# A change to a kernel

A Trainium2 kernel in raw Bass. Each change is traced through the code before it is run; then its result is given, and at the end why.

## The inputs

From the reference program:

~~~python
D_MODEL = 1024
BATCH = 1
SEQ = 512
DEPTH = 1
N_META = 16
GRID_W = 64
Q_BLOCK = 128
ROPE_THETA = 10000.0
MLA_HEADS = 4
Q_LORA = 256
KV_LORA = 128
NOPE_DIM = 128
ROPE_DIM = 64
V_DIM = 128
QK_DIM = NOPE_DIM + ROPE_DIM
GQA_HEADS = 4
GQA_KV_HEADS = 2
GQA_DIM = 128
AXIAL_HALF = GQA_DIM // 2
MLA_WIDTH = MLA_HEADS * V_DIM
GQA_WIDTH = GQA_HEADS * GQA_DIM
MIX_WIDTH = MLA_WIDTH + GQA_WIDTH
IN_SPLITS = (Q_LORA, KV_LORA, ROPE_DIM, GQA_HEADS * GQA_DIM, GQA_KV_HEADS * GQA_DIM, GQA_KV_HEADS * GQA_DIM)
IN_COLS = sum(IN_SPLITS)
IN_OFFSETS = tuple(int(o) for o in np.cumsum(IN_SPLITS)[:-1])
N_EXPERTS = 32
TOP_K = 4
D_FF = D_MODEL
SWIGLU_LIMIT = 7.0
SWIGLU_ALPHA = 1.702
RMS_EPS = 1e-6
LN_EPS = 1e-5
DEEPNORM_ALPHA = (2.0 * DEPTH) ** 0.25
DEEPNORM_BETA = (8.0 * DEPTH) ** -0.25
CHUNK = 64
N_PREV_CHUNKS = 8
BAND = (N_PREV_CHUNKS + 1) * CHUNK
HEAD_DIM = 64
H_A = 8
H_B = 4
V_DIM_B = 2 * HEAD_DIM
W_A = H_A * HEAD_DIM
QK_B = H_B * 2 * HEAD_DIM
REL_CLIP = 128
def setup_inputs(seed=0):
    out = dict(first_inputs(seed))
    for name, value in second_inputs(seed + 1).items():
        if name != "x":
            out[name + "_2"] = value
    return out
def setup_inputs(seed=0):
    import zlib
    import numpy as np
    out = dict(_drawn_inputs(seed))
    spreads = {}
    factors = {'b_router': 3.862,
     'b_gate_up': 8.0,
     'b_down': 5.836,
     'b_gate_2': 6.491,
     'rel_bias_2': 3.876,
     'lambda_q1_2': 8.0,
     'lambda_k1_2': 8.0,
     'lambda_q2_2': 64.0,
     'lambda_k2_2': 51.616,
     'subln_g_2': 5.459,
     'ln1_b_2': 2.712,
     'ln2_b_2': 2.797}
    for name, (base, spread) in spreads.items():
        noise = np.random.default_rng([zlib.crc32(name.encode()), seed]).standard_normal(out[name].shape)
        drawn = base * np.exp(spread * noise) if base else spread * noise
        out[name] = __import__('jax').numpy.asarray(drawn.astype(out[name].dtype))
    for name, factor in factors.items():
        out[name] = (out[name] * factor).astype(out[name].dtype)
    return out
~~~

## The kernel

This version passes the check below. Parts that the changes do not touch are left out, as marked.

~~~python
import math
from contextlib import ExitStack
import concourse.bass as bass
from concourse import mybir
F32 = mybir.dt.float32
I32 = mybir.dt.int32
U32 = mybir.dt.uint32
F32R = mybir.dt.float32r
ALU = mybir.AluOpType
ACT = mybir.ActivationFunctionType
AX = mybir.AxisListType
P = 128
D = 1024
KD = D // P
S = 512
NT = S // P
META = 16
L = S + META
LH = L // 2
QLORA, KVLORA, ROPE, NOPE, VDIM = 256, 128, 64, 128, 128
# ... lines 21 to 25 left out
E, TOPK = 32, 4
T = 128
EMBED_ORDER = (4, 0, 1, 2, 3)
XTRA = (S * TOPK - E) // T
ITEMS = E + XTRA
LAST = E - 1
OVER = ITEMS + 1 - LAST
# ... lines 33 to 39 left out
SW = 4096
NW, NH = 3, 2
PIECES = 4
# ... lines 43 to 47 left out
DH = 64
# ... lines 49 to 54 left out
CHAINS = {
# ... lines 56 to 80 left out
    "max_dve": [("max", 32), ("maxa", 16), ("maxb", 16)],
    "probs_dve": [("pT_out", 64), ("pTa_out", 16), ("pTb_out", 16)],
    "inv_dve": [("inv", 32), ("inva", 16), ("b_inv", 16)],
# ... lines 84 to 94 stand in the diff
    "rope_pool": [("rope_done", 14), ("rope2_done", 8)],
}
for _t in range(4):
# ... lines 98 to 105 left out
def plan_block2():
    ff = [(kind, 4 * half + c) for half in range(2) for kind in ("ff1", "ff2") for c in range(4)]
    return ([("in", c) for c in (2, 0, 1, 3, 4, 5, 6, 7)] + [("a", 0), ("in", 8), ("in", 9), ("b", 0), ("out", 0), ("out", 1)] + ff)
def build(nc, A, out):
    ctx = ExitStack()
    with ctx:
        def sb(name, shape, dt=F32):
            return ctx.enter_context(nc.sbuf_tensor(name, shape, dt))
# ... lines 114 to 117 left out
        sem = Sems()
# ... lines 119 to 122 left out
        PS = ctx.enter_context(nc.psum_tensor("PS", [P, 8, 512], F32))
# ... lines 124 to 130 left out
        colc = sb("colc", [P, 16])
# ... lines 132 to 138 left out
        tl_i = sb("tl_i", [P, ITEMS + 1], I32)
        tl_c = sb("tl_c", [P, 1], I32)
        to_i = sb("to_i", [P, ITEMS + 1], I32)
        to_c = sb("to_c", [P, 1], I32)
        xs = sb("xs", [P, 720])
# ... lines 144 to 149 stand in the diff
                n *= x
            a = of[0:parts, at:at + n]
            if len(shape) == 2:
                a = a.rearrange("p (a b) -> p a b", a=shape[0])
            if len(shape) == 3:
                a = a.rearrange("p (a b c) -> p a b c", a=shape[0], b=shape[1])
            return a
        def part(at, *shape, parts=P):
            return v(at, *shape, parts=parts, of=act_parts)
        HN = v(0, 5, D)
# ... lines 160 to 164 left out
        kpe, kpe_all = v(10896, L, parts=ROPE), v(10896, L)
# ... lines 166 to 221 left out
        pad, pad_over = xs[:, 672:672 + LAST], xs[:, 672 + LAST:672 + LAST + OVER]
# ... lines 223 to 227 left out
        iotas = v(11776, P)
        GT = part(5120, NT, P, parts=3 * E)
        Gf3 = part(5744, NT, 3 * E)
        bd3 = part(3072, D, parts=3 * E)
        bd = v(4096, D, parts=3 * E)
        wr = v(11488, KD, E)
        br = v(11744, E)
# ... lines 235 to 242 stand in the diff
        sel = part(11312, P)
        slot_gate = v(11440, ITEMS + 1)
        ln2G, ln2B = v(8192, D), v(9216, D)
        places_last = part(10240, NT, P)
        place_of = small[:, 47:48]
        yhi, ylo = part(20480, D), part(21504, D)
        W1 = [ring[:, c * BW:(c + 1) * BW] for c in range(CH)]
        W1lo = [nc.alloc_sbuf_tensor_at(f"low{c}", [P, BW], F32R, offset=ring_at + 4 * BW * c)[:, :] for c in range(CH)]
        W1hi = [part(12288 + c * BW, BW) for c in range(CS)]
        XN = v(0, NT, D)
# ... lines 253 to 297 left out
        block = ctx.enter_context(nc.Block())
        def count_high(i, c, last=False):
# ... lines 300 to 308 left out
        def past(name, value):
            on, base = BASE.get(name, (name, 0))
            return sem[on], base + value
        def signal(name, by=1):
            given[name] = given.get(name, 0) + by
            return sem[BASE.get(name, (name, 0))[0]]
        def latest(name):
            return past(name, given[name])
# ... lines 317 to 323 left out
        def _(eng):
# ... lines 325 to 329 left out
            def mm(o, lhsT, rhs, first=True, last=True, **kw):
                return eng.matmul(o, lhsT, rhs, start=first, stop=last, **kw)
# ... lines 332 to 385 left out
            def partner(n):
                if n < 2:
                    eng.wait_ge(*past("z_raw", 6))
                    m, src, w = permG[0:ROPE, 0:ROPE], kpe[:, n * LH:(n + 1) * LH], LH
                else:
                    eng.wait_ge(*past("qr_raw", n - 1))
                    m, src, w = permG[0:ROPE, 0:ROPE], qrT[:, n - 2, :], S
# ... lines 393 to 530 left out
            def project(g, t):
                eng.wait_ge(*past("oT_out", NT * g + t + 1))
                rows = slice(t * P, (t + 1) * P)
                for hf in range(2):
                    n, cols = 8 * g + 2 * t + hf, slice(hf * 512, (hf + 1) * 512)
# ... lines 536 to 557 left out
            def take(b, name, value):
                eng.wait_ge(*free[b])
                free[b] = past(name, value)
# ... lines 561 to 580 left out
            def first_rows(hf):
                take(hf, "rows_out", hf + 1)
                for t in range(NT):
                    if hf == 0:
                        eng.wait_ge(*past("first_hot", 2 * t + 2))
# ... lines 586 to 605 left out
            for t in range(NT):
                eng.wait_ge(*past("list_hot", 2 * t + 2))
                eng.wait_ge(*past("token_hot", t + 1))
                for j in range(TOPK):
                    ins = mm(PS[:, 4, 0:2 * E], OHs[:, TOPK * t + j, :], listing[:, TOPK * t + j, :], t + j == 0,
                             t + j == NT + TOPK - 2)
            ins.then_inc(put("list_psum", 4), 1)
            def prefixes():
                eng.wait_ge(*past("extras", 1))
                take(5, "prefix_out", 2)
                mm(PS[:, 5, 0:E + 1], xc.to_broadcast([E, P]), triu[0:E, 0:E + 1])
                mm(PS[0:E, 5, 64:65], triu[0:E, 0:E], xc).then_inc(put("prefix_psum", 5), 1)
            def turn_gates():
                eng.wait_ge(*past("gates_split", 1))
                take(4, "gT_out", 1)
                for t in range(NT):
                    ins = eng.transpose(PS[0:3 * E, 4, t * P:(t + 1) * P], Gf3[:, t, :].bitcast(F32), ident)
# ... lines 623 to 629 stand in the diff
                for j in range(TOPK):
                    ins = mm(PS[:, 4, 0:2 * OVER], over_hot[t % 2][:, j, :], over_tok[t % 2][:, j, :],
                             j == 0, j == TOPK - 1)
# ... lines 633 to 639 left out
            def bf3(banks, lhs, c, kk, first, last, place=None, halves=range(2)):
# ... lines 641 to 643 left out
                for n in halves:
                    mm(PS[:, banks + n, :], lh, w[0][:, n, :], first, False)
                    mm(PS[:, banks + n, :], lh, w[1][:, n, :], False, False)
                for n in halves:
                    ins = mm(PS[:, banks + n, :], ll, w[0][:, n, :], False, last)
                return ins
            def base(n):
                t, hf = n // 2, n % 2
                if n == 0:
                    eng.wait_ge(*past("gT_out", 1))
                    eng.wait_ge(*past("bd_low", 1))
# ... lines 655 to 664 stand in the diff
                    eng.wait_ge(*free[b])
# ... lines 666 to 683 stand in the diff
                    if c == 3:
                        turn_gates()
                    if c >= 4:
                        base(2 * c - 8)
# ... lines 688 to 700 stand in the diff
                            k = 2 * (c % 4) + kk
                            ins = bf3(2 * hh, (xThi[:, k, :], xTlo[:, k, :]), c, kk, False, k == KD - 1)
                        ins.then_inc(sem["gate_up_used"], 1)
                        if isinstance(i, int) and i == 1 and c == 0:
                            extras_of()
                        if isinstance(i, int) and i > 2 and c == 6:
                            eng.wait_ge(sem["down_free"], i)
                            list_over(i - 3)
                eng.wait_ge(sem["rows_in"], 16 * i + 16)
                eng.wait_ge(sem["aT_low0"], i)
                eng.wait_ge(sem["aT_low1"], i)
                turn_rows()
# ... lines 713 to 716 left out
            def down(i):
                eng.wait_ge(sem["down_free"], i)
                for hh in range(2):
                    eng.wait_ge(sem[f"aT_low{hh}"], i)
                    for c in range(8 + 2 * hh, 10 + 2 * hh):
                        eng.wait_ge(sem["low"], count_high(i, c))
                        for kk in range(2):
                            j = 2 * (c % 2) + kk
                            ins = bf3(4, (aThi[:, hh, j * T:(j + 1) * T], aTlo[:, hh, j * T:(j + 1) * T]), c, kk,
                                      hh == 0 and j == 0, hh == 1 and j == 3)
                        ins.then_inc(sem["down_used"], 1)
                        if c == 10:
# ... lines 729 to 739 stand in the diff
                        k = 2 * (c % 4) + kk
                        ins = bf3(2 * hh, (xThi[:, k, :], xTlo[:, k, :]), c, kk, False, k == KD - 1,
                                  place_last("gate_up", c))
# ... lines 743 to 745 left out
                return bf3(4, (aThi[:, hh, j * T:(j + 1) * T], aTlo[:, hh, j * T:(j + 1) * T]), c, kk,
                           hh == 0 and j == 0, hh == 1 and j == 3, place_last(kind, c), **kw)
# ... lines 748 to 774 stand in the diff
                eng.wait_ge(sem[f"aT_low{(c - 8) // 2}"], final)
                eng.wait_ge(sem["low"], count_last(final, "before", c))
# ... lines 777 to 785 left out
            for c in (8, 9):
                eng.wait_ge(sem["low"], count_last(final, "down", c))
                for kk in range(2):
                    last_down(final, "down", c, kk)
# ... lines 790 to 793 left out
            for n in range(2):
                for c in (10, 11):
                    if n == 0:
                        eng.wait_ge(sem["low"], count_last(final, "down", c))
# ... lines 798 to 801 left out
            def sum_tile(t, n):
                b = SUM_BANKS[t] + n
                mm(PS[:, b, :], places_last[:, t, :], yhi[:, n * 512:(n + 1) * 512], True, False)
                mm(PS[:, b, :], places_last[:, t, :], ylo[:, n * 512:(n + 1) * 512], False, True).then_inc(
# ... lines 806 to 884 left out
            def scores_a(q):
# ... lines 886 to 890 left out
                for e in range(2):
                    rows = slice(DH * e, DH * (e + 1))
# ... lines 893 to 1041 left out
            for half in range(2):
# ... lines 1043 to 1048 left out
                first = cur[0]
# ... lines 1050 to 1075 left out
        def _(eng):
# ... lines 1077 to 1094 left out
            eng.dma_start(lnG, A["ln_emb_g"].rearrange("(o d) -> o d", o=1).to_broadcast([P, D])).then_inc(
                signal("ln0_gb", 16), 16)
            eng.dma_start(lnB, A["ln_emb_b"].rearrange("(o d) -> o d", o=1).to_broadcast([P, D])).then_inc(
# ... lines 1098 to 1101 left out
            eng.dma_start(v(22752, 2, L, parts=ROPE), A["c_rope_m"]).then_inc(signal("rope_in", 16), 16)
# ... lines 1103 to 1107 left out
            for at in range(0, P, 32):
                eng.dma_start(partner_rows[at:at + 32, :], gqa_rows[at ^ 32:(at ^ 32) + 32, :]).then_inc(
# ... lines 1110 to 1115 left out
            eng.dma_start(ln1G, A["ln1_g"].to_broadcast([P, D])).then_inc(signal("ln1_gb", 16), 16)
            eng.dma_start(ln1B, A["ln1_b"].to_broadcast([P, D])).then_inc(signal("ln1_gb", 16), 16)
            for m, name in enumerate(("q1", "k1", "q2", "k2")):
                eng.dma_start(lamv[:, m, :], A[f"lambda_{name}_2"].to_broadcast([P, DH])).then_inc(
# ... lines 1120 to 1124 left out
            eng.dma_start(br, A["b_router"].to_broadcast([P, E])).then_inc(signal("router_in", 16), 16)
# ... lines 1126 to 1131 left out
                    eng.wait_ge(sem["gate_up_used"], 8 * i + (c - 7))
                    load_chunk(e, c)
            def down_loads(i, e):
# ... lines 1135 to 1143 stand in the diff
            for c in range(8):
                eng.wait_ge(sem["gate_up_used"], 8 + (c - 7))
                load_chunk(1, c)
# ... lines 1147 to 1149 left out
            with eng.Fori(2, LAST) as i:
# ... lines 1151 to 1153 left out
            n_extra = eng.value_load(meta_i[0:1, 17:18], min_val=0, max_val=XTRA)
            with eng.Fori(0, XTRA) as o:
                with eng.If(o < n_extra):
                    e = eng.value_load(meta_i[0:1, bass.ds(o + 1, 1)], min_val=0, max_val=E - 1)
                    gate_up_loads(o + LAST, e)
                    e = eng.value_load(meta_i[0:1, bass.ds(o, 1)], min_val=0, max_val=E - 1)
                    down_loads(o + LAST, e)
# ... lines 1161 to 1170 left out
            src = {"in": lambda c: col(c),
# ... lines 1172 to 1178 left out
            for n, (kind, c) in enumerate(plan_block2()):
                if n < 2:
                    eng.wait_ge(sem["gate_up_used"], final * 8 + (2 * n + 2))
                if n == 2:
# ... lines 1183 to 1186 left out
                    eng.dma_start(ln2G, A["ln2_g"].to_broadcast([P, D])).then_inc(signal("ln2_gb", 16), 16)
                    eng.dma_start(ln2B, A["ln2_b"].to_broadcast([P, D])).then_inc(signal("ln2_gb", 16), 16)
# ... lines 1189 to 1214 left out
        def _(eng):
# ... lines 1216 to 1228 left out
            def centre(n):
                t = EMBED_ORDER[n]
                rows = P if t < NT else META
                eng.wait_ge(*past("ln0_scale", n + 1))
                A_(HN[0:rows, t, :], HN[0:rows, t, :], ACT.Identity, scale=rst[0:rows, t:t + 1],
                   bias=small[0:rows, 24 + t:25 + t]).then_inc(signal("ln0_out"), 1)
            for n, t in enumerate(EMBED_ORDER):
                rows = P if t < NT else META
# ... lines 1237 to 1242 left out
            for k in range(0, KD, 2):
                eng.wait_ge(*past("hT_psum", k + 1))
                A_(HT[:, k, 0:S], bank_of("hT_psum", k + 1), ACT.Identity, scale=embc[:, k:k + 1],
                   bias=embc[:, KD + k:KD + k + 1]).then_inc(signal("hT_act"), 1)
# ... lines 1247 to 1291 left out
            def probs(u):
# ... lines 1293 to 1297 left out
                A_(Pb[:, u % 2, :].rearrange("p (a k) -> p a k", a=2), PS[:, b - 1:b + 1, 0:LH], ACT.Exp,
                          bias=small[:, u % 2:u % 2 + 1], scale=sc, accum_out=small[:, 4 + u % 4:5 + u % 4]).then_inc(
# ... lines 1300 to 1312 left out
            def heads_std(g):
                A_(std[:, 4 * g:4 * g + 4], small[:, 16 + 4 * g:20 + 4 * g], ACT.Sqrt, scale=1.0 / 512,
                   bias=EPS_1).then_inc(signal("o_std"), 1)
# ... lines 1316 to 1347 left out
            def chunk_high(i, c, first=False, last=False):
# ... lines 1349 to 1357 left out
                A_(W1hi[c % CS], W1[c], ACT.Copy).then_inc(sem["high"], 1)
            def turned_tile(t):
                eng.wait_ge(*past("h1T_psum", 2 * t + 1))
                A_(H1T[:, 0:4, t * P:(t + 1) * P], four(bank_of("h1T_psum", 2 * t + 1)), ACT.Copy).then_inc(
                    signal("h1T_act"), 1)
                eng.wait_ge(*past("ln1_out", t + 1))
# ... lines 1364 to 1371 left out
            def gate_exp(t):
                eng.wait_ge(*past("tile_routed", 3 * t + 2))
                A_(gate[:, t, :], v8[:, t, 0:TOPK], ACT.Exp, bias=grec[:, t:t + 1],
                          accum_out=gsum[:, t:t + 1]).then_inc(signal("gate_exp"), 1)
            for c in (1, 2):
                chunk_high(0, c, first=True)
# ... lines 1378 to 1382 left out
            for t in range(NT):
                eng.wait_ge(*past("tile_routed", 3 * t + 3))
# ... lines 1385 to 1393 stand in the diff
                A_(xg[:, hf * 512:(hf + 1) * 512], bank_of("rows_psum", hf + 1), ACT.Copy).then_inc(
                    signal("rows_out"), 1)
            def rows_high(n):
                eng.wait_ge(sem["rows_turned"], n + 1)
                A_(xThi.rearrange("p k s -> p (k s)"), PS[:, 6:8, :].rearrange("p a b -> p (a b)"),
                   ACT.Copy).then_inc(sem["xT_high"], 1)
            eng.wait_ge(*past("count_psum", 1))
            A_(cntc, bank_of("count_psum", 1)[0:E, 0:1], ACT.Copy).then_inc(signal("count_out"), 1)
            rows_high(0)
            for c in range(4, CS):
                chunk_high(0, c, first=True)
            def sigmoid(i, hh, again=True):
                eng.wait_ge(sem["gate_up_used"], 8 * i + (4 * hh + 4))
                if again:
                    eng.wait_ge(sem[f"glu_act{hh}"], i)
                gate_up = PS[:, 2 * hh:2 * hh + 2, :].rearrange("s b (m e) -> s b m e", e=2)
                A_(sg[:, hh, :].rearrange("s (b m) -> s b m", b=2), gate_up[:, :, :, 0], ACT.Sigmoid,
                   scale=1.702).then_inc(sem[f"sig_done{hh}"], 1)
            def act_high(i, hh):
                eng.wait_ge(sem[f"act_turned{hh}"], i)
                A_(aThi[:, hh, :], PS[:, 6 + hh, :], ACT.Copy).then_inc(sem[f"aT_high{hh}"], 1)
            def take_product(i):
                eng.wait_ge(sem["down_used"], 4 * i)
                eng.wait_ge(sem["added"], 16 * i - 16)
                A_(yb, PS[:, 4:6, :].rearrange("p a b -> p (a b)"), ACT.Copy,
                   scale=slot_gate[:, bass.ds(i - 2, 1)]).then_inc(sem["down_free"], 1)
# ... lines 1420 to 1438 left out
            A_(prefix, bank_of("prefix_psum", 1)[:, 0:E + 1], ACT.Copy).then_inc(signal("prefix_out"), 1)
            A_(prec, bank_of("prefix_psum", 1)[0:E, 64:65], ACT.Copy).then_inc(signal("prefix_out"), 1)
# ... lines 1441 to 1443 left out
            A_(bd3, bd, ACT.Copy).then_inc(signal("bd_high"), 1)
            eng.wait_ge(*past("gated", 1))
# ... lines 1446 to 1499 left out
            def split_piece(n, m):
                cols = slice(m * SW // PIECES, (m + 1) * SW // PIECES)
# ... lines 1502 to 1517 left out
            for m in range(PIECES):
                cols = slice(m * SW // PIECES, (m + 1) * SW // PIECES)
# ... lines 1520 to 1585 left out
            def probs_b(u):
# ... lines 1587 to 1589 left out
                for m, e in enumerate((e1b, e2b)):
                    b = bank_of("sb_psum", 2 * u + m + 1)
                    A_(e[:, u % 2, 0:n], b[:, 0:n], ACT.Exp, scale=DH ** -0.5,
                              bias=small[:, 2 * (u % 2) + m:2 * (u % 2) + m + 1],
# ... lines 1594 to 1660 left out
            for t in range(NT):
                ln_std(4, t + 1, t)
                for hf in range(2):
                    cols = slice(hf * 512, (hf + 1) * 512)
# ... lines 1665 to 1668 left out
        def _(eng):
            ts, tt, stt = eng.tensor_scalar, eng.tensor_tensor, eng.scalar_tensor_tensor
# ... lines 1671 to 1705 left out
            def centring(n):
                t = EMBED_ORDER[n]
                rows = P if t < NT else META
# ... lines 1709 to 1822 left out
            def take_heads(g, t):
                n, rows = NT * g + t + 1, slice(t * P, (t + 1) * P)
# ... lines 1825 to 1913 left out
            def first_hot(t):
# ... lines 1915 to 1929 left out
            for t in range(NT):
                tt(picked[:, TOPK * t:TOPK * (t + 1), :], OH[:, TOPK * t:TOPK * (t + 1), :],
                   R2[:, t:t + 1, :].to_broadcast([P, TOPK, E]), ALU.mult).then_inc(signal("dve_step"), 1)
            eng.wait_ge(*latest("dve_step"))
            tt(gate, gate, grec.rearrange("p (t o) -> p t o", o=1).to_broadcast([P, NT, TOPK]), ALU.mult).then_inc(
                signal("dve_step"), 1)
            eng.tensor_reduce(rankp, picked, AX.X, ALU.add).then_inc(signal("dve_step"), 1)
            eng.wait_ge(*latest("dve_step"))
            for t in range(NT):
                tt(OHs[:, TOPK * t:TOPK * (t + 1), :], iotas.rearrange("p (o e) -> p o e", o=1).to_broadcast([P, TOPK, P]),
                   spread(rankp[:, TOPK * t:TOPK * (t + 1)], P), ALU.is_equal).then_inc(signal("list_hot"), 1)
                tt(listing[:, TOPK * t:TOPK * (t + 1), E:2 * E], OH[:, TOPK * t:TOPK * (t + 1), :],
                   spread(gate[:, t, :], E), ALU.mult).then_inc(signal("list_hot"), 1)
            def rows_low(n):
                eng.wait_ge(sem["xT_high"], n + 1)
                tt(xTlo.rearrange("p k s -> p (k s)"), PS[:, 6:8, :].rearrange("p a b -> p (a b)"),
                   xThi.rearrange("p k s -> p (k s)").bitcast(F32), ALU.subtract).then_inc(sem["xT_low"], 1)
            def base(n):
# ... lines 1948 to 1950 left out
                stt(x, x, ALPHA, bank_of("base_psum", n + 1), ALU.mult, ALU.add).then_inc(signal("based"), 1)
            def swiglu(i, hh, again=True):
                eng.wait_ge(sem[f"sig_done{hh}"], i + 1)
                gate_up = PS[:, 2 * hh:2 * hh + 2, :].rearrange("s b (m e) -> s b m e", e=2)
                ts(lb[:, hh, :].rearrange("s (b m) -> s b m", b=2), gate_up[:, :, :, 1], 8.0, -6.0, ALU.min,
                   ALU.max).then_inc(sem[f"lin_sat{hh}"], 1)
                if again:
                    eng.wait_ge(sem[f"act_turned{hh}"], i)
                tt(gb[:, hh, :].rearrange("s (b m) -> s b m", b=2), gate_up[:, :, :, 0],
                   sg[:, hh, :].rearrange("s (b m) -> s b m", b=2), ALU.mult).then_inc(sem[f"glu_act{hh}"], 1)
                eng.wait_ge(sem[f"glu_act{hh}"], i + 1)
                eng.wait_ge(sem[f"lin_sat{hh}"], i + 1)
                stt(gb[:, hh, :], gb[:, hh, :], GLU_TOP, lb[:, hh, :], ALU.min, ALU.mult).then_inc(
                    sem[f"a_ready{hh}"], 1)
            def act_low(i, hh):
                eng.wait_ge(sem[f"aT_high{hh}"], i)
                tt(aTlo[:, hh, :], PS[:, 6 + hh, :], aThi[:, hh, :].bitcast(F32), ALU.subtract).then_inc(
                    sem[f"aT_low{hh}"], 1)
            def list_items():
                listed = bank_of("list_psum", 1)
                ts(pad, listed[:, 0:LAST], 0.0, PAD1, ALU.is_equal, ALU.mult).then_inc(signal("dve_step"), 1)
                eng.wait_ge(*latest("dve_step"))
                stt(to_i[:, 0:LAST], listed[:, 0:LAST], -1.0, pad, ALU.add, ALU.add).then_inc(
                    signal("places_listed"), 1)
                eng.tensor_copy(slot_gate[:, 0:LAST], listed[:, E:E + LAST]).then_inc(signal("gates_listed"), 1)
            def name_over():
                eng.wait_ge(*past("extra_psum", 1))
                of = bank_of("extra_psum", 1)
                eng.tensor_copy(meta_i[0:1, 0:1], iotas[0:1, LAST - 1:LAST]).then_inc(signal("over_named"), 1)
# ... lines 1980 to 1985 stand in the diff
                of = bank_of("over_psum", t + 1)[:, 0:2 * OVER]
                eng.wait_ge(*past("over_psum", t + 1))
                if t == 0:
                    eng.tensor_copy(over_sum, of).then_inc(signal("over_added"), 1)
                else:
                    eng.wait_ge(*past("over_added", t))
                    tt(over_sum, of, over_sum, ALU.add).then_inc(signal("over_added"), 1)
            def list_over():
                cols = slice(LAST, ITEMS + 1)
                eng.wait_ge(*past("over_added", NT))
                ts(tl_i[:, cols], over_sum[:, 0:OVER], -1.0, 0.0, ALU.add, ALU.max).then_inc(signal("over_listed"), 1)
                ts(pad_over, over_sum[:, 0:OVER], 0.0, PAD1, ALU.is_equal, ALU.mult).then_inc(signal("dve_step"), 1)
                eng.wait_ge(*latest("dve_step"))
# ... lines 1999 to 2010 stand in the diff
                "p t k e -> p t e k"), AX.X, ALU.add).then_inc(signal("gated"), 1)
            eng.wait_ge(*past("list_psum", 1))
            ts(tl_i[:, 0:LAST], bank_of("list_psum", 1)[:, 0:LAST], -1.0, 0.0, ALU.add, ALU.max).then_inc(
                signal("tokens_listed"), 1)
# ... lines 2015 to 2047 left out
            tt(lamn, small[:, 45:46], small[:, 44:45], ALU.subtract).then_inc(signal("dve_step"), 1)
# ... lines 2049 to 2086 left out
            eng.tensor_copy(place_of, tl_c[:, :]).then_inc(signal("dve_step"), 1)
# ... lines 2088 to 2095 left out
            def split_piece(n, m):
                cols = slice(m * SW // PIECES, (m + 1) * SW // PIECES)
# ... lines 2098 to 2107 left out
            def low_product(n):
                eng.wait_ge(*past("y_hi", n + 1))
                cols = slice(n * 512, (n + 1) * 512)
# ... lines 2111 to 2116 left out
            for t in range(NT):
                eng.wait_ge(*past(f"sum{t}_in", 16))
                for n in range(2):
                    x = XN[:, t, n * 512:(n + 1) * 512]
                    at = (3 * n + t if t < 3 else 6 + n) + 1
# ... lines 2122 to 2142 left out
                eng.tensor_reduce(small[:, 32:34], e, AX.X, ALU.max).then_inc(signal("dve_step"), 1)
# ... lines 2144 to 2209 left out
            def heads_low(g, tiles=range(NT)):
                for t in tiles:
                    rows = o2_rows(t, g)
# ... lines 2213 to 2289 left out
        def _(eng):
# ... lines 2291 to 2339 left out
            eng.dma_start(hank.bitcast(I32), A["positions_2"].to_broadcast([P, S])).then_inc(signal("pos_in", 16), 16)
# ... lines 2341 to 2347 left out
            ts(S2, S2, ROUND, None, ALU.subtract).then_inc(signal("pool_step"), 1)
            eng.wait_ge(*latest("pool_step"))
            for part in TWO_PI_PARTS:
                ts(maskb, S2, -part, None, ALU.mult).then_inc(signal("pool_step"), 1)
# ... lines 2352 to 2356 left out
            eng.iota(iotas, [[1, P]], base=0, channel_multiplier=0, allow_small_or_imprecise_dtypes=True).then_inc(
# ... lines 2358 to 2361 left out
            eng.wait_ge(*latest("pool_step"))
            tt(C2, C2, C2, ALU.mult).then_inc(signal("pool_step"), 1)
# ... lines 2364 to 2379 stand in the diff
            eng.wait_ge(*latest("pool_step"))
            tt(xc, xt2[:, 0:1], xt2[:, 1:2], ALU.add).then_inc(signal("pool_step"), 1)
            eng.wait_ge(*latest("pool_step"))
            tt(xc, xc, xt2[:, 2:3], ALU.add).then_inc(signal("extras"), 1)
            for t in range(NT):
                eng.wait_ge(*past(f"h1_{t}_out", 16))
            eng.wait_ge(*past("tokens_listed", 1))
            def gather(n):
                eng.sem_inc(sem["pool_passed"], 1)
                eng.tensor_copy(tl_c[:, :], tl_i[:, bass.ds(n, 1)]).then_inc(sem["rows_named"], 1)
                eng.wait_ge(sem["rows_named"], n)
                eng.sem_inc(sem["pool_passed"], 1)
                eng.indirect_dma_start(out=xg, out_offset=None, in_=h1_d,
                                       in_offset=bass.IndirectOffsetOnAxis(ap=tl_c[:, 0:1], axis=0)
                                       ).then_inc(sem["rows_in"], 16)
            def next_rows(i):
                eng.wait_ge(sem["rows_turned"], i + 1)
# ... lines 2397 to 2404 stand in the diff
            def across(x):
                return x.rearrange("p (o e) -> p o e", o=1).to_broadcast([P, NT, E])
            def count_past():
# ... lines 2408 to 2411 left out
                ts(Fm[:, 0:16], iotas[0:E, 0:16], prec, None, ALU.is_ge).then_inc(signal("extra_of"), 1)
                ts(first_item, prefix[:, 0:E], float(LAST), None, ALU.add).then_inc(signal("pool_step"), 1)
                ts(last_at, prefix[:, E:E + 1], float(LAST), None, ALU.add).then_inc(signal("pool_step"), 1)
                eng.wait_ge(*latest("pool_step"))
                ts(first_item[:, LAST:E], first_item[:, LAST:E], last_at, -1.0, ALU.subtract, ALU.add).then_inc(
                    signal("pool_step"), 1)
                ts(beyond, R2, float(T), None, ALU.is_ge).then_inc(signal("pool_step"), 1)
                ts(more_past, R2, float(2 * T), None, ALU.is_ge).then_inc(signal("pool_step"), 1)
# ... lines 2420 to 2422 left out
                ts(more_past, R2, float(3 * T), None, ALU.is_ge).then_inc(signal("pool_step"), 1)
# ... lines 2424 to 2428 left out
                ts(more_past, tiles_past, -float(T), None, ALU.mult).then_inc(signal("pool_step"), 1)
                eng.wait_ge(*latest("pool_step"))
                tt(more_past, more_past, R2, ALU.add).then_inc(signal("pool_step"), 1)
                ts(beyond[:, :, 0:LAST], beyond[:, :, 0:LAST], -1.0, None, ALU.add).then_inc(signal("pool_step"), 1)
                ts(beyond[:, :, LAST:E], beyond[:, :, LAST:E], last_at, None, ALU.add).then_inc(signal("pool_step"), 1)
                eng.wait_ge(*latest("pool_step"))
            def pick(x, to):
# ... lines 2436 to 2446 left out
                tt(to.rearrange("p (k o) -> p k o", o=1), picked[:, :, 0:1], picked[:, :, 1:2], ALU.add).then_inc(
                    signal("pool_step"), 1)
                eng.wait_ge(*latest("pool_step"))
            def over_table(t):
# ... lines 2451 to 2453 left out
                for k in range(TOPK):
                    n = TOPK * t + k
                    ts(hot[:, k, :], iotas, slotf[:, n:n + 1], None, ALU.is_equal).then_inc(signal("pool_step"), 1)
# ... lines 2457 to 2522 left out
            def load_bias(pair):
                to, src = bias_of[pair % 2], A["c_bias"][2 * pair:2 * pair + 2].rearrange("h p s -> p h s")
                eng.dma_start(to[0:DH, :, 0:S - DH], src[0:DH, :, 0:S - DH]).then_inc(signal(f"bias{pair}_in", 16), 16)
                eng.dma_start(to[DH:P], src[DH:P]).then_inc(signal(f"bias{pair}_in", 16), 16)
            for to in bias_of:
                eng.memset(to[0:DH, :, S - DH:S], NEG).then_inc(signal("bias_masked"), 1)
# ... lines 2529 to 2554 left out
def constants():
# ... lines 2556 to 2562 left out
    part = i.copy()
    rot = i % 64 < 16
    part[rot] = (i[rot] // 64) * 64 + (i[rot] % 64 + 8) % 16
    mats[:, 2] = eye[part]
    mats[:, 3] = (i[:, None] < i[None, :]).astype(f)
    mats[:, 4] = 1.0
    cols = np.zeros((P, 16), f)
    cols[:, 0], cols[:, 1], cols[:, 2] = LN_EPS, RMS1, RMS2
    inv = f(500000.0) ** (-np.arange(0, 16, 2, dtype=f) / f(16))
    d = i % 64
    cols[rot, 3] = inv[d[rot] % 8]
    cols[rot, 4] = np.where(d[rot] < 8, -1.0, 1.0)
# ... lines 2575 to 2581 stand in the diff
    column = np.concatenate([x % 64, m])
    tabs = []
    for p in (pos, row, column):
# ... lines 2585 to 2588 left out
    return {"c_mats": mats, "c_cols": cols, "c_rope_m": np.ascontiguousarray(rope_m, f),
            "c_rope_g": np.ascontiguousarray(rope_g, f)}
def kernel(**inputs):
# ... lines 2592 to 2607 left out
    A = {name: nc.dram_tensor(name, a.shape, mybir.dt.from_np(a.dtype), kind="ExternalInput").ap()
# ... lines 2609 to 2613 left out
~~~

## The check

Each version is built for the chip and then run in the instruction-level simulator with its race detector on. The run must end, and the outputs must be finite and agree with the reference within bounds. A version can fail by a data race, a semaphore race, a deadlock, NaN or inf, wrong values, a read of memory that it has not written, or a refusal by the build. The simulator fills memory that was never written with NaN and refuses most reads of bytes that still belong to an earlier tile.

## Change 1, to the kernel above

~~~diff
--- before.py
+++ after.py
@@ -84,11 +84,11 @@
     "turned_gains": [("oT_out", 8), ("o2T_lo", 8)],
     "residual_dve": [("mix", 16), ("y_lo", 2), ("summed", 8), ("mix2", 8), ("ff_out", 16)],
     "routing_dve": [("lam_dot", 2), ("tile_routed", 3 * 4), ("based", 8)],
-    "lists_dve": [("first_hot", 8), ("list_hot", 8), ("bias_lo", 2), ("gated", 1), ("tokens_listed", 1), ("places_listed", 1),
-                  ("gates_listed", 1), ("over_named", 3), ("over_added", 4), ("over_listed", 3)],
-    "routing_pool": [("sel_made", 1), ("bias_one", 1), ("bias_padded", 1), ("extras", 1),
+    "lists_dve": [("first_hot", 8), ("list_hot", 8), ("bias_lo", 1), ("gated", 1), ("tokens_listed", 1), ("places_listed", 1),
+                  ("gates_listed", 1), ("over_named", 4), ("over_added", 4), ("over_listed", 3)],
+    "routing_pool": [("sel_made", 2), ("bias_one", 1), ("extras", 1),
                      ("gates_split", 1), ("bd_low", 1), ("extra_of", 1), ("over_made", 4)],
-    "lists_act": [("token_hot", 4), ("bias_hi", 2), ("bd_high", 1), ("gates_high", 2)],
+    "lists_act": [("token_hot", 4), ("bias_hi", 1), ("bd_high", 1), ("gates_high", 2)],
     "biased_dve": [("sa_biased", 16), ("sb_masked", 16)],
     "added": [("pos_in", 16)],
     "places_dve": [("placed", 4)],
@@ -144,6 +144,7 @@
         ident, permG, permB, triu, ones = (cm[:, i, :] for i in range(5))
         EPS_LN, EPS_1, EPS_2, INV, SGN = (colc[:, i:i + 1] for i in range(5))
         TOKID1, PAD1, PMOD = colc[:, 6:10], colc[:, 10:11], colc[:, 11:12]
+        IS_LOW, HIGH_SIGN, PMOD_B = colc[:, 12:13], colc[:, 13:14], colc[:, 14:15]
         def v(at, *shape, parts=P, of=act):
             n = 1
             for x in shape:
@@ -235,8 +236,9 @@
         gb, sg, lb = v(0, 2, 512), v(1024, 2, 512), v(2048, 2, 512)
         yb = v(3072, D)
         aThi, aTlo = part(4096, 2, 4 * T), part(5120, 2, 4 * T)
-        bias2 = part(6144, 2 * D)
-        bgu = v(0, 2 * D, parts=2 * E)
+        bias2 = part(6144, D)
+        bgu, bias_signed = v(0, D), v(1024, D)
+        sel_b, selall_b = part(7168, P), v(7296, ITEMS + 1)
         xThi, xTlo = part(8192, KD, T), part(9216, KD, T)
         xg = v(10240, D)
         selall = v(11264, ITEMS + 1)
@@ -623,7 +625,7 @@
                 ins.then_inc(put("gT_psum", 4), 1)
             def extras_of():
                 eng.wait_ge(*past("extra_of", 1))
-                take(5, "over_named", 3)
+                take(5, "over_named", 5)
                 mm(PS[:, 5, 0:XTRA + 2], ones[0:E, :], Fm[:, 0:XTRA + 2]).then_inc(put("extra_psum", 5), 1)
             def list_over(t):
                 eng.wait_ge(*past("over_made", t + 1))
@@ -655,10 +657,12 @@
                 b = 4 + n % 2
                 take(b, "based", n + 1)
                 mm(PS[:, b, :], GT[:, t, :], bd3[:, hf * 512:(hf + 1) * 512]).then_inc(put("base_psum", b), 1)
-            def bias(hh, first):
-                for n in range(2):
-                    cols = slice((2 * hh + n) * 512, (2 * hh + n + 1) * 512)
-                    ins = mm(PS[:, 2 * hh + n, :], sel, bias2[:, cols], first, not first)
+            def bias(block, late=False, more=False):
+                which = (sel, sel_b)[block]
+                for q in range(4):
+                    rows, first = slice(32 * q, 32 * q + 32), not (late and q < 2 or more)
+                    ins = mm(PS[:, q, :], which[rows, :], bias2[rows, block * 512:(block + 1) * 512], first,
+                             late and q < 2)
                 return ins
             def first_gate_up():
                 for b in range(4):
@@ -666,18 +670,14 @@
                 eng.wait_ge(sem["xT_low"], 1)
                 for c in range(8):
                     hh = c // 4
-                    if c == 4:
-                        eng.wait_ge(*past("bias_lo", 2))
-                        bias(1, True)
                     eng.wait_ge(sem["low"], count_high(0, c))
                     for kk in range(2):
                         k = 2 * (c % 4) + kk
                         ins = bf3(2 * hh, (xThi[:, k, :], xTlo[:, k, :]), c, kk, hh == 0 and k == 0, hh == 1 and k == KD - 1)
                     if c == 3:
-                        eng.wait_ge(sem["sel_ready"], 1)
+                        eng.wait_ge(sem["sel_ready"], 2)
                         eng.wait_ge(*past("bias_lo", 1))
-                        eng.wait_ge(*past("bias_padded", 1))
-                        ins = bias(0, False)
+                        ins = bias(0, late=True)
                     ins.then_inc(sem["gate_up_used"], 1)
                     if c == 0:
                         prefixes()
@@ -688,13 +688,15 @@
                         base(2 * c - 7)
                 eng.wait_ge(sem["rows_in"], 16)
                 turn_rows()
-            def gate_up(i):
+            def gate_up(i, blocks):
                 eng.wait_ge(sem["xT_low"], i + 1)
-                eng.wait_ge(sem["sel_ready"], i + 1)
+                eng.wait_ge(sem["sel_ready"], 2 * i + 2)
                 for hh in range(2):
                     eng.wait_ge(sem[f"lin_sat{hh}"], i)
                     eng.wait_ge(sem[f"glu_act{hh}"], i)
-                    bias(hh, True)
+                for n, block in enumerate(blocks):
+                    bias(block, more=n > 0)
+                for hh in range(2):
                     for c in range(4 * hh, 4 * hh + 4):
                         eng.wait_ge(sem["low"], count_high(i, c))
                         for kk in range(2):
@@ -729,11 +731,11 @@
                             turn_gated(i, 0)
                 turn_gated(i, 1)
             def last_gate_up(i, hh):
-                eng.wait_ge(sem[f"lin_sat{hh}"], i)
-                eng.wait_ge(sem[f"glu_act{hh}"], i)
-                for n in range(2):
-                    cols = slice((2 * hh + n) * 512, (2 * hh + n + 1) * 512)
-                    mm(PS[:, 2 * hh + n, :], sel, bias2[:, cols], True, False)
+                if hh == 0:
+                    for b in range(2):
+                        eng.wait_ge(sem[f"lin_sat{b}"], i)
+                        eng.wait_ge(sem[f"glu_act{b}"], i)
+                    bias(1)
                 for c in range(4 * hh, 4 * hh + 4):
                     eng.wait_ge(sem["low"], count_last(i, "gate_up", c))
                     for kk in range(2):
@@ -748,27 +750,28 @@
             first_gate_up()
             turn_gated(0, 0)
             turn_gated(0, 1)
-            gate_up(1)
+            gate_up(1, (0,))
             for b in (4, 5):
                 eng.wait_ge(*free[b])
             down(1)
             for i in range(2, NT + 3):
-                gate_up(i)
+                gate_up(i, (i // 16,))
                 if i > 2:
                     eng.wait_ge(*past("over_added", i - 2))
                 down(i)
-            with eng.Fori(NT + 3, LAST) as i:
-                gate_up(i)
-                down(i)
+            for first, last in ((NT + 3, 16), (16, LAST)):
+                with eng.Fori(first, last) as i:
+                    gate_up(i, (first // 16,))
+                    down(i)
             eng.wait_ge(sem["meta_ready"], 1)
             n_extra = eng.value_load(meta_i[0:1, 17:18], min_val=0, max_val=XTRA)
             with eng.Fori(0, XTRA) as o:
                 with eng.If(o < n_extra):
-                    gate_up(o + LAST)
+                    gate_up(o + LAST, (0, 1))
                     down(o + LAST)
             final = n_extra + LAST
             eng.wait_ge(sem["xT_low"], final + 1)
-            eng.wait_ge(sem["sel_ready"], final + 1)
+            eng.wait_ge(sem["sel_ready"], 2 * final + 2)
             last_gate_up(final, 0)
             eng.wait_ge(sem["down_free"], final)
             for c in range(8, CH):
@@ -1135,9 +1138,12 @@
                 for c in range(8, CH):
                     eng.wait_ge(sem["down_used"], 4 * i + (c - 11))
                     load_chunk(e, c)
-            eng.wait_ge(*past("ln1_out", 2))
-            for half in range(2):
-                eng.dma_start(bgu[half * E:(half + 1) * E, :], A["b_gate_up"][0]).then_inc(signal("bias_in", 16), 16)
+            eng.wait_ge(*past("ln1_out", 1))
+            for q in range(4):
+                src = A["b_gate_up"][0].rearrange("(b r) c -> r b c", r=16)[:, :, q * 512:(q + 1) * 512]
+                for at in (32 * q, 32 * q + 16):
+                    eng.dma_start(bgu[at:at + 16, :].rearrange("p (b c) -> p b c", b=2), src).then_inc(
+                        signal("bias_in", 16), 16)
             eng.wait_ge(*past("mix_psum", 16))
             for c in range(4, 10):
                 load_chunk(0, c)
@@ -1385,9 +1391,7 @@
                 A_(listing[:, TOPK * t:TOPK * (t + 1), 0:E], OH[:, TOPK * t:TOPK * (t + 1), :], ACT.Copy,
                    scale=TOKID1[:, t:t + 1]).then_inc(signal("token_hot"), 1)
             eng.wait_ge(*past("bias_one", 1))
-            for hh in range(2):
-                cols = slice(hh * D, (hh + 1) * D)
-                A_(bias2[0:2 * E, cols], bgu[:, cols], ACT.Copy).then_inc(signal("bias_hi"), 1)
+            A_(bias2, bgu, ACT.Copy).then_inc(signal("bias_hi"), 1)
             chunk_high(0, 3, first=True)
             for hf in range(2):
                 eng.wait_ge(*past("rows_psum", hf + 1))
@@ -1980,6 +1984,8 @@
                 ts(meta_i[0:1, 1:18], of[0:1, 0:17], float(LAST), None, ALU.min).then_inc(signal("over_named"), 1)
                 ts(selall[:, LAST:ITEMS], of[:, 0:XTRA + 1], float(LAST), PMOD, ALU.min, ALU.is_equal).then_inc(
                     signal("over_named"), 1)
+                ts(selall_b[:, LAST:ITEMS], of[:, 0:XTRA + 1], float(LAST), PMOD_B, ALU.min, ALU.is_equal).then_inc(
+                    signal("over_named"), 1)
                 eng.wait_ge(*latest("over_named"))
                 eng.sem_inc(sem["meta_ready"], 1)
             def add_over(t):
@@ -1999,12 +2005,11 @@
                 stt(to_i[:, cols], over_sum[:, 0:OVER], -1.0, pad_over, ALU.add, ALU.add).then_inc(
                     signal("over_listed"), 1)
                 eng.tensor_copy(slot_gate[:, cols], over_sum[:, OVER:2 * OVER]).then_inc(signal("over_listed"), 1)
-            for hh in range(2):
-                cols = slice(hh * D, (hh + 1) * D)
-                eng.wait_ge(*past("bias_hi", hh + 1))
-                eng.wait_ge(*past("bias_one", 1))
-                tt(bias2[0:E, cols], bgu[0:E, cols], bias2[0:E, cols].bitcast(F32), ALU.subtract).then_inc(
-                    signal("bias_lo"), 1)
+            eng.wait_ge(*past("bias_hi", 1))
+            eng.wait_ge(*past("bias_one", 1))
+            ts(bias_signed, bias2.bitcast(F32), HIGH_SIGN, None, ALU.mult).then_inc(signal("dve_step"), 1)
+            eng.wait_ge(*latest("dve_step"))
+            stt(bias2, bgu, IS_LOW, bias_signed, ALU.mult, ALU.add).then_inc(signal("bias_lo"), 1)
             rows_low(0)
             eng.wait_ge(*past("list_hot", 2 * NT))
             eng.tensor_reduce(Gf, listing.rearrange("p (t k) c -> p t k c", k=TOPK)[:, :, :, E:2 * E].rearrange(
@@ -2364,16 +2369,17 @@
             eng.wait_ge(*latest("pool_step"))
             ts(C2, C2, -2.0, 1.0, ALU.mult, ALU.add).then_inc(signal("angles_done"), 1)
             eng.wait_ge(*latest("angles_done"))
-            ts(selall[:, 0:LAST], iotas[:, 0:LAST], PMOD, None, ALU.is_equal).then_inc(signal("sel_made"), 1)
+            for x, rows in ((selall, PMOD), (selall_b, PMOD_B)):
+                ts(x[:, 0:LAST], iotas[:, 0:LAST], rows, None, ALU.is_equal).then_inc(signal("sel_made"), 1)
             eng.wait_ge(*latest("sel_made"))
-            eng.tensor_copy(sel, selall[:, 0:1].to_broadcast([P, P])).then_inc(sem["sel_ready"], 1)
-            eng.wait_ge(*past("bias_in", 32))
-            up = bgu.rearrange("e (m t) -> e m t", t=2)[:, :, 1]
+            for to, x in ((sel, selall), (sel_b, selall_b)):
+                eng.tensor_copy(to, x[:, 0:1].to_broadcast([P, P])).then_inc(sem["sel_ready"], 1)
+            eng.wait_ge(*past("bias_in", 128))
+            up = bgu.rearrange("p (m t) -> p m t", t=2)[:, :, 1]
             ts(up, up, 1.0, None, ALU.add).then_inc(signal("bias_one"), 1)
             eng.wait_ge(*latest("bias_one"))
             eng.wait_ge(*past("logits_psum", NT))
             eng.wait_ge(*past("first_hot", 2 * NT))
-            eng.memset(bias2[2 * E:P, :].bitcast(F32), 0.0).then_inc(signal("bias_padded"), 1)
             eng.wait_ge(*past("count_out", 1))
             for m in range(3):
                 ts(xt2[:, m:m + 1], cntc, float(T * (m + 1)), None, ALU.is_gt).then_inc(signal("pool_step"), 1)
@@ -2397,8 +2403,8 @@
                 gather(i + 1)
             def select(n):
                 eng.sem_inc(sem["pool_passed"], 1)
-                eng.tensor_copy(sel, selall[:, bass.ds(n, 1)].to_broadcast([P, P])).then_inc(
-                    sem["sel_ready"], 1)
+                for to, x in ((sel, selall), (sel_b, selall_b)):
+                    eng.tensor_copy(to, x[:, bass.ds(n, 1)].to_broadcast([P, P])).then_inc(sem["sel_ready"], 1)
             def pooled(ins, name="pool_step"):
                 ins.then_inc(signal(name), 1)
                 eng.wait_ge(*latest(name))
@@ -2575,7 +2581,10 @@
     for t in range(NT):
         cols[:, 6 + t] = t * P + i + 1
     cols[:, 10] = S + 1 + i
-    cols[:, 11] = i % E
+    cols[:, 11] = i % 16
+    cols[:, 12] = i % 32 // 16
+    cols[:, 13] = 1 - 2 * cols[:, 12]
+    cols[:, 14] = i % 16 + 16
     x, m = np.arange(S), np.arange(META)
     pos = np.concatenate([META + x, m])
     row = np.concatenate([x // 64, -np.ones(META, int)])
~~~

### Trace

1. Hunks in order.
 - CHAINS: `bias_lo` and `bias_hi` go 2→1, `over_named` 3→4, `sel_made` 1→2; `bias_padded` is gone.
 - Names: columns 12, 13 and 14 of `colc` become IS_LOW, HIGH_SIGN and PMOD_B.
 - Buffers: `bias2` shrinks to 6144..7168, `bgu` to 0..1024. New are `bias_signed` 1024..2048, `sel_b` 7168..7296 and `selall_b` 7296..7344.
 - PE `extras_of`: `take(5, "over_named", 3)` becomes 5.
 - PE `bias`: four 32-row matmuls into banks 0..3. `first_gate_up`, `gate_up`, `last_gate_up` and the loops follow it.
 - Loads: eight bias DMAs. ACT: one high copy. DVE: `over_named` gains one instruction, and the low part takes two.
 - Pool: both selectors are made, and the memset is gone. The constants gain columns.

2. Bias layout. Row p has q = p//32, low = (p%32)//16 and r = p%16. The source view `"(b r) c -> r b c"` with r=16 puts expert 16b+r in row r, columns 512b.. of quarter q. Block 0 selects `PMOD = i % 16` against experts 0..15. Block 1 selects `i % 16 + 16` against 16..31. For high rows the DVE computes bgu·0 + high, and for low rows bgu·1 − high, so the 32-row product gives high + low. `up` adds 1 to odd columns; every 512-column piece starts even, so the parity holds. Eight DMAs of 16 reach the 128 awaited. Whether the omitted part of CHAINS bounds `bias_in` cannot be read.

3. Flags in `bias`. With `late=True` and q<2, first = not True = False and last = True, which closes the groups in banks 0 and 1 after c==3. For q≥2, first is True and last False, so banks 2 and 3 start there and `bf3` for hh==1 continues them to k==7. With blocks (0, 1), the second call has more=True, so first=False everywhere and it accumulates. The row tiles start at partitions 0, 32, 64 and 96, which the Trainium skill's TensorE page lists as tile positions. Each bank gets one row tile, so no two different 32-row tiles meet in a bank.

4. Which block for which item? Item 1 uses (0,). Items 2..6 use `i // 16` = 0. Fori(7,16) uses 0, Fori(16,31) uses 16//16 = 1. Extra items use both blocks. The last item uses `bias(1)`. Is the last item always in block 1? Its column of `selall_b` comes from `min(of, LAST)`; if the entry past the extras resolves to 31, PMOD_B picks r = 15. The preset `meta_i` 0:1 is LAST−1+1 = 31 too, in keeping with expert 31 closing the sequence. Left as plausible, since part of the fill of `Fm` is omitted.

5. Selector counts. Setup gives `sel_ready` 2, and each `select` adds 2. Waits are 2 at item 0, `2 * i + 2` at item i and `2 * final + 2` at the end: 4 for i=1, 34 for i=16. These agree. The call sites of `select` are omitted; formerly `sel` was also read before the bf3 of the same item, so the release through `gate_up_used` comes no earlier than before for either buffer.

6. `bias_signed` shares 1024..2048 with `sg`. The first `sigmoid(0, 0)` waits for `gate_up_used` 4. The PE raises that after `past("bias_lo", 1)`, which the DVE signals on finishing its read of `bias_signed`. Closed. The ACT copy reads `bgu` and writes `bias2`; the DVE `stt` waits for its own `dve_step` before it reads `bias_signed`. Closed as well.

7. `sel_b` and `selall_b` are now written by the Pool after `angles_done`, in columns that `bias2` formerly owned. The removed memset sat behind `logits_psum` and `first_hot`. Does an older buffer live in 7168..7344 at the earlier time? The definitions at lines 160–221 are left out, so this is an open risk and not a finding.

8. Bank 5 and `over_named`. How many increments does `name_over` make? There are four: `meta_i[0:1, 0:1]`, `meta_i[0:1, 1:18]`, `selall` and `selall_b`. CHAINS agrees with `("over_named", 4), ("over_added", 4)`. But the PE has `take(5, "over_named", 5)`. In `take`, `free[b] = past(name, value)`, and `past` returns `base + value`. That is base+5 on the shared semaphore `lists_dve`, although the name owns only base+1..base+4. Value base+5 is `over_added` 1, the next entry of the chain.

9. Who waits on it? `extras_of()` runs inside `gate_up(1, (0,))` at c==0. After `gate_up(1)` comes:
 `for b in (4, 5): eng.wait_ge(*free[b])`, then `down(1)`.
 Nothing printed in `gate_up(1)` takes bank 5 again: `base` runs in `first_gate_up`, and `list_over` needs `i > 2`. So the PE waits there for `lists_dve` ≥ base+5.

10. Can base+5 arrive? The first `over_added` comes from `add_over(0)`, which begins with `eng.wait_ge(*past("over_psum", t + 1))`, thus `over_psum` 1. The matmul that signals it is in `list_over(0)`, called at `i > 2 and c == 6`, so in `gate_up(3)`. The PE reaches that only after `down(1)`, `gate_up(2)` and `down(2)`. It is stopped before `down(1)`. The PE therefore needs the DVE's add, and the add needs a later PE matmul.

11. Could another signal supply the missing one? Only names of that chain raise the semaphore. Those before `over_named` are counted in its base. Of those after it, `over_listed` first waits for `over_added` NT. With the old constants, 3 increments met a wait of 3; now 4 increments meet a wait of 5. No schedule supplies it.

12. Weighing. The bias algebra, accumulation flags and selector counts trace correctly. The early write at 7168..7344 is a possible race whose deciding definitions are unseen. The wait of step 9 is certain on every schedule. The forecast is a hang: the PE stops before `down(1)` on `lists_dve`.

Verdict before the run: it deadlocks (chance of passing: 3 in 100).

### Result

The version failed with a data race.

~~~text
RaceCondition: Single-core race (core 0)
WRITE(act) without proper synchronization with prior op READ(act_parts_50) which is PE instruction #768, but this WRITE is only synchronized with PE instructions through #735.
Prior Instruction I-1220 :  PE Matmult out=[dt.float32@PS_set+512:[[4096, 128], [1, 512]]] in=[dt.float32r@act_parts_50_set+7168:[[26624, 128], [1, 512]], dt.float32r@act_parts_50_set+10624:[[26624, 128], [1, 128]]] start_tensor_calc=False stop_tensor_calc=False tile_size=(128, 128) tile_position=(0, 0) 
Current Instruction I-12561 :  PL TensorScalarPtr out=[dt.float32@act_set+7296:[[26624, 128], [1, 31]]] in=[dt.float32@act_set+11776:[[26624, 128], [1, 31]], dt.float32@colc_set+14:[[16, 128], [1, 1]]] op0=AluOpType.is_equal reverse0=False op1=AluOpType.bypass reverse1=False apply_transpose=False is_tensor_scalar_addr=False is_scalar_tensor_tensor=False is_tensor_tensor_scan=False negate_second_output=False  update:S[routing_pool]++1
~~~

## Trying a fix

The message names a Pool `TensorScalarPtr` that writes 31 columns at 7296 from `iotas` (11776) and `colc` column 14. That is `ts(x[:, 0:LAST], ...)` for `selall_b` with `PMOD_B`. PE #768, a full 128-row matmul into bank 1, reads 7168..7680; the Pool is ordered only behind PE #735. It is likely a `project` matmul. This is the open risk of step 7: `sel_b` and `selall_b` took columns of the old `bias2`, but their writes come right after `angles_done`. The old memset there waited for `logits_psum` and `first_hot`. A repair must make the selectors behind those two waits; waiting for #768 alone may leave a later tenant. Since `sel_made` then follows `bias_one`, their order in `routing_pool` must swap. The wait for `over_named` 5 (steps 8 to 11) needs 4.

~~~diff
--- before.py
+++ after.py
@@ -87,5 +87,5 @@
     "lists_dve": [("first_hot", 8), ("list_hot", 8), ("bias_lo", 1), ("gated", 1), ("tokens_listed", 1), ("places_listed", 1),
                   ("gates_listed", 1), ("over_named", 4), ("over_added", 4), ("over_listed", 3)],
-    "routing_pool": [("sel_made", 2), ("bias_one", 1), ("extras", 1),
+    "routing_pool": [("bias_one", 1), ("sel_made", 2), ("extras", 1),
                      ("gates_split", 1), ("bd_low", 1), ("extra_of", 1), ("over_made", 4)],
     "lists_act": [("token_hot", 4), ("bias_hi", 1), ("bd_high", 1), ("gates_high", 2)],
@@ -626,5 +626,5 @@
             def extras_of():
                 eng.wait_ge(*past("extra_of", 1))
-                take(5, "over_named", 5)
+                take(5, "over_named", 4)
                 mm(PS[:, 5, 0:XTRA + 2], ones[0:E, :], Fm[:, 0:XTRA + 2]).then_inc(put("extra_psum", 5), 1)
             def list_over(t):
@@ -2370,9 +2370,4 @@
             ts(C2, C2, -2.0, 1.0, ALU.mult, ALU.add).then_inc(signal("angles_done"), 1)
             eng.wait_ge(*latest("angles_done"))
-            for x, rows in ((selall, PMOD), (selall_b, PMOD_B)):
-                ts(x[:, 0:LAST], iotas[:, 0:LAST], rows, None, ALU.is_equal).then_inc(signal("sel_made"), 1)
-            eng.wait_ge(*latest("sel_made"))
-            for to, x in ((sel, selall), (sel_b, selall_b)):
-                eng.tensor_copy(to, x[:, 0:1].to_broadcast([P, P])).then_inc(sem["sel_ready"], 1)
             eng.wait_ge(*past("bias_in", 128))
             up = bgu.rearrange("p (m t) -> p m t", t=2)[:, :, 1]
@@ -2381,4 +2376,9 @@
             eng.wait_ge(*past("logits_psum", NT))
             eng.wait_ge(*past("first_hot", 2 * NT))
+            for x, rows in ((selall, PMOD), (selall_b, PMOD_B)):
+                ts(x[:, 0:LAST], iotas[:, 0:LAST], rows, None, ALU.is_equal).then_inc(signal("sel_made"), 1)
+            eng.wait_ge(*latest("sel_made"))
+            for to, x in ((sel, selall), (sel_b, selall_b)):
+                eng.tensor_copy(to, x[:, 0:1].to_broadcast([P, P])).then_inc(sem["sel_ready"], 1)
             eng.wait_ge(*past("count_out", 1))
             for m in range(3):
~~~

The selectors are now written where the old memset wrote the same columns, so the old readers are done. `sel_ready` still reaches 2 before the PE needs it at c==3, and `routing_pool` rises in chain order. Bank 5 waits for the four increments that `name_over` makes. Left risks are unprinted: a wait of `select` on `over_named`, or other users of 7168..7344. A pass is likelier than not. Chance of passing: 77 in 100.

The patched version passed the check.

The run confirms both mends together; it tests neither alone, and the patched version was not run on a chip. The patch cures the race and keeps the change, but adds more order than needed. "A repair must make the selectors behind those two waits" is too strict: only `sel_b` and `selall_b` lie in the raced columns, and any order that covers the last reads there would serve; `selall` and `sel`, at 11264 and 11312, give up their early write. The moved writes also stand behind `bias_in`, and the printed lines do not show which wait covers #768. The old memset wrote partitions 64 to 127 only, so that its waits also cover the readers of the other partitions rests on the run. Naming the read a `project` matmul guessed at left-out lines.

## Why change 1 failed

A buffer's columns are free for a first write only when that write is ordered after the last accesses there, here through the writer's waits; the message reports a breach of this rule, and the architecture page of the Trainium skill calls unsynchronised access to the same memory a real hazard. Before the change, `logits_psum` and `first_hot` held the Pool's own write back. The TensorE page has matmuls complete in program order, so a late enough PE signal covers an earlier read. A chip could feed selector values into that matmul, so it could be harmed too.

The second fault has its own rule: a wait on a chained name for more than that name's increments waits for the next name, and it hangs if the next name's signal needs the waiter.

The trace in hindsight. Step 7 had the place: it noted 7168..7344 and that the removed memset sat behind `logits_psum` and `first_hot`, then left it as an open risk. Step 12 ranked it below the hang, so its forecast missed the result. The printed clue was that the memset of `bias2[2 * E:P, :]`, on the same engine and columns, was held behind both waits, while the new write stood before them. That loss of protection deserved the first rank, also because it comes earlier in the run.

The hang of steps 8 to 11 does follow from the code, but it was never seen in a run: the race stopped the failing version first, and the patched version waits for 4.

Step 4 is wrong in its arithmetic: `iotas` has `base=0`, so `iotas[0:1, LAST - 1:LAST]` holds 30, the expert of item 30 whose down chunks are loaded there, not 31.

To carry over. When a buffer moves into columns another buffer held, compare what orders its first write with what ordered the old first write there; a removed write that stood behind waits shows waits that were enough for the rows it wrote.
